# Two-layer transformer encoder with RMS norms, two attention types and MLPs

A Trainium2 kernel in Tile, and a series of changes to it. Each change is traced through the code, then its result is given.

The kernel keeps the residual of 256 tokens transposed in `xs` and streams weights from HBM in half units through `raw`, splitting each into F32R high and low parts so that the Tensor engine builds near-fp32 products in PSUM. Every fourth k step of a unit calls `tick`, which runs the tasks queued by `later`: norms, scores, softmax weights and value products fall between the projection matmuls. `finish_norm` sums `ssq` over partitions, computes 1/sqrt on Scalar and Vector with one correction step, and returns `along`, which broadcasts the result to all partitions. Heads computed before the norm is ready wait in `norm["waiting"]` with their `z` tiles held. Pools with fixed buffer counts per tag supply all tiles, and the framework derives the semaphores between engines from the reads and writes of each tile.

## The inputs

The reference program's inputs, by name, type and shape:

~~~text
x: float32 [1, 256, 2048]
attn_norm: float32 [2, 2048]
mlp_norm: float32 [2, 2048]
w_mlp_in: float32 [2, 2048, 8192]
w_mlp_out: float32 [2, 8192, 2048]
even_w_in: float32 [1, 2048, 6144]
even_rpb: float32 [1, 8, 15, 31]
even_w_out: float32 [1, 2048, 2048]
odd_w_qkv: float32 [1, 2048, 3072]
odd_sink: float32 [1, 16]
odd_w_out: float32 [1, 2048, 2048]
final_norm: float32 [2048]
~~~

## The kernel

This version passes the check below.

~~~python
from contextlib import ExitStack
import concourse.bass as bass
import concourse.tile as tile
from concourse import mybir
from concourse._compat import with_exitstack
F32 = mybir.dt.float32
F32R = mybir.dt.float32r
AF = mybir.ActivationFunctionType
ALU = mybir.AluOpType
AX = mybir.AxisListType
PSUM = bass.MemoryType.PSUM
P = 128
T = 256
D = 2048
KT = D // P
FF = 8192
NH = 16
NKV = 4
GRID = 64
NEG = -1e30
EPS = 1e-6
SCALE = 128.0 ** -0.5
TW = 384
HALF = KT // 2
LO_AT = 16
RAW_BUFS = 6
LATE = 12
PART_BUFS = 5
LAGS_0 = (5,4,3)
LAGS_1 = (4,5,3)
LAGS_END = (3,3,2)
def slopes(n):
    return [2.0 ** (-8.0 * (i + 1) / n) for i in range(n)]
@with_exitstack
def encoder(ctx: ExitStack, tc: tile.TileContext, a: dict, outT: bass.AP):
    nc = tc.nc
    const = ctx.enter_context(tc.tile_pool(name="const", bufs=1))
    raw = ctx.enter_context(tc.tile_pool(name="raw", bufs=RAW_BUFS))
    whi = ctx.enter_context(tc.tile_pool(name="whi", bufs=PART_BUFS))
    wlo = ctx.enter_context(tc.tile_pool(name="wlo", bufs=PART_BUFS))
    held_w = ctx.enter_context(tc.tile_pool(name="held_w", bufs=3))
    work = ctx.enter_context(tc.tile_pool(name="work", bufs=3))
    acc_ps = ctx.enter_context(tc.tile_pool(name="acc_ps", bufs=3, space=PSUM))
    aux_ps = ctx.enter_context(tc.tile_pool(name="aux_ps", bufs=1, space=PSUM))
    xs = const.tile([P, KT, T], F32, name="xs")
    u = const.tile([P, KT, 2, T], F32R, name="u")
    g = const.tile([P, 5, KT], F32, name="g")
    tabs = const.tile([P, 3, TW], F32, name="tabs")
    mask_a = const.tile([P, GRID], F32, name="mask_a")
    sink = const.tile([P, NH], F32, name="sink")
    sink_neg = const.tile([P, NH], F32, name="sink_neg")
    ident = const.tile([P, P], F32, name="ident")
    ones = const.tile([P, P], F32, name="ones")
    eps = const.tile([P, 1], F32, name="eps")
    ssq = const.tile([P, T], F32, name="ssq")
    rb = const.tile([P, T], F32, name="rb")
    rb2 = const.tile([P, T], F32, name="rb2")
    rcol = const.tile([P, 2], F32, name="rcol")
    warmed = const.tile([P, 1], F32, name="warmed")
    gate = const.tile([P, 1 + 32], F32, name="gate")
    nc.scalar.dma_start(g, a["gains"])
    nc.vector.memset(ones, 1.0)
    nc.vector.memset(eps, EPS)
    def warm(func, after):
        nc.scalar.activation(warmed, after, func)
    warm(AF.Sqrt, eps)
    def split(hi, lo, src):
        nc.scalar.activation(hi, src, AF.Copy)
        nc.vector.tensor_sub(lo, src, hi.bitcast(F32))
    AHEAD = 2
    pending = []
    loaded = []
    def need(units, held=0, flat=False):
        for i, src in enumerate(units):
            pending.extend([(src[:, :HALF, :], HALF, flat),
                            (src[:, HALF:, :], HALF - 2 if i < held else HALF, flat)])
    def part_rows(n, hi_pool=whi, lo_pool=wlo, tag=""):
        h = hi_pool.tile([P, n, P], F32R, name=tag + "h")
        l = lo_pool.tile([P, n * P + 64], F32R, name=tag + "l")
        return h, l[:, LO_AT:LO_AT + n * P].rearrange("p (k c) -> p k c", c=P)
    def load_halves(n):
        while pending and len(loaded) < n:
            src, n, flat = pending.pop(0)
            r = raw.tile([P, HALF, P], F32, name="r")
            nc.sync.dma_start(r, src)
            h, l = part_rows(HALF)
            if flat:
                h, l = (w.rearrange("p k c -> p (k c)") for w in (h, l))
                split(h, l, r.rearrange("p k c -> p (k c)"))
                loaded.append((h, l, None))
                continue
            split(h[:, :n, :], l[:, :n, :], r[:, :n, :])
            tiles = [(h[:, k, :], l[:, k, :]) for k in range(n)]
            if n < HALF:
                h, l = part_rows(2, held_w, held_w, "h")
                split(h, l, r[:, n:, :])
                tiles += [(h[:, k, :], l[:, k, :]) for k in range(2)]
            loaded.append((h, l, tiles))
    def take_half():
        load_halves(AHEAD + 1)
        return loaded.pop(0)
    def take_unit():
        return take_half()[2] + take_half()[2]
    now = [0]
    tasks = []
    def later(steps, fn):
        tasks.append((now[0] + steps, len(tasks), fn))
        tasks.sort(key=lambda t: t[0])
    def run_due():
        while tasks and tasks[0][0] <= now[0]:
            tasks.pop(0)[2]()
    def tick():
        now[0] += 1
        run_due()
    def finish_tasks():
        while tasks:
            now[0] = max(now[0], tasks[0][0])
            run_due()
    def k_range(ps, parts, act, ks, first=True, last=True, summed=False):
        for k in ks:
            h, l = parts[k]
            start, stop = first and k == 0, last and k == KT - 1
            if summed:
                nc.tensor.matmul(ps[:, :T], h, act[:, k, 0, :], start=start, stop=False)
                nc.tensor.matmul(ps[:, :T], h, act[:, k, 1, :], start=False, stop=False)
            else:
                nc.tensor.matmul(ps, h, act[:, k].rearrange("p a t -> p (a t)"),
                                 start=start, stop=False)
            nc.tensor.matmul(ps[:, :T], l, act[:, k, 0, :], start=False, stop=stop)
            if k % 4 == 3:
                tick()
    def score_bank():
        return aux_ps.tile([P, 2, T], F32, name="s_ps", bufs=2).rearrange("p a t -> p (a t)")
    def unit(done, act, srcs=1, summed=False, ps=None):
        if ps is None:
            ps = acc_ps.tile([P, 2 * T], F32, name="acc")
        for i in range(srcs):
            k_range(ps, take_unit(), act[:, i * KT:(i + 1) * KT], range(KT), i == 0, i == srcs - 1, summed)
        done(ps)
    def some_units(done, act):
        ps = [acc_ps.tile([P, 2 * T], F32, name="acc") for _ in done]
        parts = []
        for i in range(len(done)):
            parts.append(take_unit())
            if act is not u:
                assert heads_done >= set(range(KT - 2))
            k_range(ps[i], parts[i], act, range(KT - 2))
        if act is not u:
            finish_tasks()
        for i in range(len(done)):
            k_range(ps[i], parts[i], act, range(KT - 2, KT))
            done[i](ps[i])
    def joined(ps):
        t = work.tile([P, T], F32, name="t", bufs=2)
        nc.scalar.activation(t, ps[:, T:], AF.Copy)
        z = work.tile([P, T], F32, name="z", bufs=4)
        nc.vector.tensor_add(z, ps[:, :T], t)
        return z
    def gained(k, which, x=None):
        gk = g[:, which, k:k + 1]
        if x is None:
            x = xs[:, k, :]
        if which == 4:
            nc.scalar.activation(x, x, AF.Copy, scale=gk)
        else:
            nc.scalar.activation(u[:, k, 0, :], x, AF.Copy, scale=gk)
            nc.vector.scalar_tensor_tensor(u[:, k, 1, :], x, gk, u[:, k, 0, :].bitcast(F32),
                                           op0=ALU.mult, op1=ALU.subtract)
    def squares(k, x=None):
        if x is None:
            x = xs[:, k, :]
        if k == 0:
            nc.scalar.activation(ssq, x, AF.Square)
        else:
            sq = work.tile([P, T], F32, name="sq", bufs=2)
            nc.scalar.activation(sq, x, AF.Square)
            nc.vector.tensor_add(ssq, ssq, sq)
    norm = {"ready": False, "waiting": []}
    def finish_norm(last=None, to=None):
        ps = aux_ps.tile([P, 512], F32, name="m_ps", bufs=2)
        parts = [ssq] if last is None else [ssq, last]
        for j in range(2):
            for n, part in enumerate(parts):
                nc.tensor.matmul(ps[:, j:j + 1], part[:, j * P:(j + 1) * P], ones[:, 0:1],
                                 start=n == 0, stop=n == len(parts) - 1)
        r0, v, e = (work.tile([P, 2], F32, name=n, bufs=1) for n in ("r0", "v", "e"))
        nc.scalar.activation(r0, ps[:, :2], AF.Sqrt, bias=eps, scale=1.0 / D)
        nc.vector.tensor_scalar(v, ps[:, :2], 1.0 / D, EPS, op0=ALU.mult, op1=ALU.add)
        nc.vector.reciprocal(r0, r0)
        nc.vector.scalar_tensor_tensor(e, r0, -0.5, r0, op0=ALU.mult, op1=ALU.mult)
        nc.vector.tensor_mul(e, e, v)
        nc.vector.scalar_tensor_tensor(rcol, e, 1.5, r0, op0=ALU.add, op1=ALU.mult)
        diag = work.tile([P, 2, P], F32, name="diag", bufs=1)
        for j in range(2):
            nc.vector.tensor_scalar(diag[:, j, :], ident, rcol[:, j:j + 1], None, op0=ALU.mult)
        def along():
            out = aux_ps.tile([P, 512], F32, name="m_ps", bufs=2)
            nc.tensor.matmul(out[:, :T], ones, diag.rearrange("p j t -> p (j t)"), start=True, stop=True)
            to(out[:, :T])
        return along
    def norm_for_heads():
        def to(r):
            nc.vector.tensor_copy(rb, r)
            norm["ready"] = True
            while norm["waiting"]:
                norm["waiting"].pop(0)()
        later(2, finish_norm(to=to))
        warm(AF.Exp, rcol[:, 0:1])
    def norm_for_mlp():
        def to(r):
            nc.scalar.activation(rb2, r, AF.Square)
        later(2, finish_norm(to=to))
        norm["ready"] = False
    def head_parts(pool, name, bufs, scale, keep):
        def done(ps):
            z = joined(ps)
            def rest():
                nc.vector.scalar_tensor_tensor(z, z, scale, rb, op0=ALU.mult, op1=ALU.mult)
                w = pool.tile([P, 2, T], F32R, name=name, bufs=bufs)
                split(w[:, 0, :], w[:, 1, :], z)
                keep.append(w)
            if norm["ready"]:
                rest()
            else:
                norm["waiting"].append(rest)
        return done
    def value_products(ps, k, h, l):
        for j in range(2):
            js = slice(j * P, (j + 1) * P)
            out = ps[:, j * T:(j + 1) * T].rearrange("p (a c) -> p a c", a=2)
            for n, (x, y) in enumerate(((0, h), (0, l), (1, h))):
                nc.tensor.matmul(out, u[:, k, x, js], y, start=k == 0 and j == 0 and n == 0,
                                 stop=k == KT - 1 and n == 2, skip_group_check=True)
    def value_pair(pool, keep):
        ps = acc_ps.tile([P, 2 * T], F32, name="acc")
        for half in range(2):
            parts = [take_half()[:2] for _ in range(2)]
            for kk in range(HALF):
                h, l = (w[:, (kk % 4) * T:(kk % 4 + 1) * T].rearrange("p (a c) -> p a c", a=2)
                        for w in parts[kk // 4])
                value_products(ps, half * HALF + kk, h, l)
                if kk % 2 == 1:
                    tick()
        keep_values(pool, keep, ps)
    def keep_values(pool, keep, ps):
        assert norm["ready"]
        ps = ps.rearrange("p (a t) -> p a t", a=2)
        w = pool.tile([P, 2, 2, T], F32R, name="v", bufs=1)
        for j in range(2):
            nc.scalar.activation(w[:, 0, j, :], ps[:, j, :], AF.Copy, scale=rcol[:, j:j + 1])
            nc.vector.scalar_tensor_tensor(w[:, 1, j, :], ps[:, j, :], rcol[:, j:j + 1],
                                           w[:, 0, j, :].bitcast(F32), op0=ALU.mult, op1=ALU.subtract)
        keep.append(w)
    def attend(pool, o, head, q, k, v, side, biases, lags, sunk=False):
        def scores():
            if not q or not k:
                later(1, scores)
                return
            qh, kh, bias = q[0], k[0], biases()
            s_ps = aux_ps.tile([P, 2, T], F32, name="s_ps", bufs=2)
            for i in range(2):
                qs = slice(i * P, (i + 1) * P)
                for n, (x, y) in enumerate(((0, 0), (0, 1), (1, 0))):
                    nc.tensor.matmul(s_ps[:, i, :], qh[:, x, qs], kh[:, y, :], start=n == 0, stop=n == 2)
            s = pool.tile([P, 2, T], F32, name="s", bufs=2)
            st = pool.tile([P, 8], F32, name="st", bufs=4)
            rd = pool.tile([P, 2], F32, name="rd", bufs=4)
            for i in range(2):
                nc.vector.tensor_tensor_reduce(s[:, i, :], s_ps[:, i, :], bias[i], -1.0, 3e38,
                                               ALU.add, ALU.min, st[:, i:i + 1])
            nm, den = st[:, 0:2], st[:, 2:4]
            if sunk:
                nc.vector.tensor_scalar(nm, nm, sink_neg[:, head:head + 1], None, op0=ALU.min)
            for i in range(2):
                nc.scalar.activation(s[:, i, :], s[:, i, :], AF.Exp, bias=st[:, i:i + 1], scale=-1.0,
                                     accum_out=st[:, 2 + i:3 + i])
            if sunk:
                nc.scalar.activation(st[:, 6:8], nm, AF.Exp, bias=sink[:, head:head + 1])
                nc.vector.tensor_add(den, den, st[:, 6:8])
            nc.vector.reciprocal(rd, den)
            for i in range(2):
                nc.vector.tensor_scalar(s[:, i, :], s[:, i, :], rd[:, i:i + 1], None, op0=ALU.mult)
            later(lags[1], lambda: weights(s))
        def weights(s):
            p_ps = aux_ps.tile([P, 2, T], F32, name="p_ps", bufs=1)
            for j in range(2):
                for i in range(2):
                    nc.tensor.transpose(p_ps[:, j, i * P:(i + 1) * P], s[:, i, j * P:(j + 1) * P], ident)
            pt = pool.tile([P, 2, 2, T], F32R, name="pt", bufs=2)
            split(pt[:, 0], pt[:, 1], p_ps)
            state["pt"] = pt
            state["at"] = now[0]
            try_values()
        def try_values():
            if not v or now[0] < state["at"] + lags[2]:
                later(1, try_values)
            else:
                values()
        def values():
            pt, vv = state["pt"], v[0]
            o_ps = aux_ps.tile([P, 512], F32, name="m_ps", bufs=2)
            n = 0
            for j in range(2):
                for x, y in ((0, 0), (0, 1), (1, 0)):
                    nc.tensor.matmul(o_ps[:, :T], vv[:, x, j, side * P:(side + 1) * P], pt[:, y, j, :],
                                     start=n == 0, stop=n == 5)
                    n += 1
            split(o[:, head, 0, :], o[:, head, 1, :], o_ps[:, :T])
            heads_done.add(head)
        state = {}
        later(lags[0], scores)
    heads_done = set()
    def project_out(o, which):
        def done(c):
            def fn(ps):
                z = joined(ps)
                nc.vector.tensor_add(xs[:, c, :], xs[:, c, :], z)
                gained(c, which)
                squares(c)
            return fn
        some_units([done(c) for c in range(3)], o)
        heads_done.clear()
        for c in range(3, KT):
            unit(done(c), o, ps=score_bank() if c == 3 else None)
            if c == 8:
                warm(AF.Sqrt, ssq[:, 0:1])
    def toeplitz(pool, slope, which):
        def fn():
            t = pool.tile([P, TW], F32, name="toep", bufs=2)
            made = nc.vector.scalar_tensor_tensor(t, tabs[:, 0, :], -slope, tabs[:, which, :],
                                                  op0=ALU.mult, op1=ALU.add)
            if which == 1:
                tc.keep_in_program_order(made)
            return [t[:, P - P * i:P - P * i + T] for i in range(2)]
        return fn
    def mlp(layer, which_next):
        with tc.tile_pool(name=f"mlp{layer}", bufs=1) as pool:
            for b in range(2):
                hid = pool.tile([P, 2 * KT, 2, T], F32R, name="hid")
                def hidden(j):
                    def fn(ps):
                        z = joined(ps)
                        nc.vector.scalar_tensor_tensor(z, z, 0.0, z, op0=ALU.max, op1=ALU.mult)
                        split(hid[:, j, 0, :], hid[:, j, 1, :], z)
                    return fn
                def added(c, final):
                    def fn(ps):
                        if final:
                            last_added(ps)
                            return
                        z = joined(ps)
                        y = work.tile([P, T], F32, name="y", bufs=1)
                        nc.vector.tensor_mul(y, z, rb2)
                        nc.vector.tensor_add(xs[:, c, :], xs[:, c, :], y)
                        if b == 1:
                            if which_next == 4:
                                squares(c)
                                gained(c, which_next)
                            else:
                                gained(c, which_next)
                                squares(c)
                    return fn
                if b == 0:
                    some_units([hidden(0), hidden(1)], u)
                    later(2, norm_for_mlp)
                for j in range(2 if b == 0 else 0, 2 * KT):
                    unit(hidden(j), u)
                for c in range(KT):
                    final = which_next == 4 and b == 1 and c == KT - 1
                    unit(added(c, final), hid, srcs=2, summed=final)
    w0, w1 = a["even_w_in"], a["odd_w_qkv"]
    for p in range(1, 8):
        base = 2 * p if p < 4 else 24 + 2 * (p - 4)
        for i in range(2):
            need([w0[base + i], w0[base + 8 + i]])
        need([a["even_w_v"][p, i] for i in range(2)], flat=True)
    need([a["even_w_out"][c] for c in range(KT)], 3)
    def mlp_units(layer):
        for b in range(2):
            need([a["w_mlp_in"][layer, b * 2 * KT + j] for j in range(2 * KT)],
                 2 if b == 0 else 0)
            need([a["w_mlp_out"][layer, b, c, i] for c in range(KT) for i in range(2)])
    mlp_units(0)
    for p in range(2):
        need([w1[NH + 2 * p + i] for i in range(2)], 2 if p == 0 else 0)
        need([a["odd_w_v"][p, i] for i in range(2)], flat=True)
        need([w1[8 * p + i] for i in range(8)])
    need([a["odd_w_out"][c] for c in range(KT)], 3)
    mlp_units(1)
    wps = aux_ps.tile([P, 512], F32, name="m_ps", bufs=2)
    for _ in range(10):
        nc.tensor.matmul(wps[:, :P], ones, ones, start=True, stop=True)
    packs = []
    for k in range(KT):
        r = raw.tile([P, HALF, P], F32, name="r")
        nc.sync.dma_start(r, a["start"][k])
        packs.append(r)
    sps = [acc_ps.tile([P, 2 * T], F32, name="acc") for _ in range(2)]
    sps += [score_bank() for _ in range(2)]
    vps = aux_ps.tile([P, 2, T], F32, name="p_ps", bufs=1).rearrange("p a t -> p (a t)")
    for k in range(KT):
        r = packs[k]
        x = r[:, :2, :].rearrange("p a c -> p (a c)")
        gained(k, 0, x)
        h, l = (w[:, :6, :] for w in part_rows(HALF))
        split(h, l, r[:, 2:, :])
        squares(k, x)
        if k == LATE:
            opened = nc.gpsimd.tensor_copy(gate[:, 0:1], r[:, 0, 0:1]).ins
        for i in range(4):
            nc.tensor.matmul(sps[i], h[:, i, :], u[:, k].rearrange("p a t -> p (a t)"), start=k == 0, stop=False)
            nc.tensor.matmul(sps[i][:, :T], l[:, i, :], u[:, k, 0, :], start=False, stop=k == KT - 1)
        value_products(vps, k, h[:, 4:, :], l[:, 4:, :])
    with tc.issue_after(opened):
        nc.gpsimd.dma_start(ident, a["ident"])
        nc.gpsimd.dma_start(mask_a, a["mask_a"])
    later(1, norm_for_heads)
    with tc.tile_pool(name="attn0", bufs=1) as pool:
        o = pool.tile([P, NH, 2, T], F32R, name="o")
        sl = slopes(8)
        def grid_bias(h):
            def fn():
                rel = rels[h]
                return [rel[:, 2 - 2 * i:6 - 2 * i, :].rearrange("p j c -> p (j c)") for i in range(2)]
            return fn
        rels = []
        def make_grid_bias(h):
            rel = pool.tile([P, 6, GRID], F32, name="rel", bufs=4)
            nc.gpsimd.dma_start(rel, a["rpb"][h])
            nc.gpsimd.tensor_tensor(rel, rel, mask_a[:, None, :].to_broadcast([P, 6, GRID]), op=ALU.add)
            rels.append(rel)
        with tc.issue_after(opened):
            for h in range(2):
                make_grid_bias(h)
            nc.gpsimd.dma_start(tabs, a["tabs"])
            nc.gpsimd.dma_start(sink, a["sink"].partition_broadcast(P))
            nc.gpsimd.tensor_scalar(sink_neg, sink, -1.0, None, op0=ALU.mult)
        def bias_of(h):
            return grid_bias(h) if h < 8 else toeplitz(pool, sl[h - 8], 1)
        q, k, v = [[], []], [[], []], []
        load_halves(1)
        for i in range(2):
            for j, (dst, name, sc) in enumerate(((q, "q", SCALE), (k, "k", 1.0))):
                head_parts(pool, name, 2, sc, dst[i])(sps[2 * i + j])
            load_halves(2)
            attend(pool, o, i, q[i], k[i], v, i, bias_of(i), (LAGS_0[0] + 4 * i,) + LAGS_0[1:])
        norm["waiting"].append(lambda v=v: keep_values(pool, v, vps))
        for p in range(1, 8):
            for h in range(2 * p, 2 * p + 2):
                if h < 8:
                    make_grid_bias(h)
            if p < 5:
                ks = slice(4 * p - 4, 4 * p)
                nc.sync.dma_start(xs[:, ks, :], a["xT"][:, ks, :])
            q, k, v = [[], []], [[], []], []
            for i in range(2):
                for j, (dst, name, sc) in enumerate(((q, "q", SCALE), (k, "k", 1.0))):
                    unit(head_parts(pool, name, 2, sc, dst[i]), u)
                h = 2 * p + i
                attend(pool, o, h, q[i], k[i], v, i, bias_of(h), LAGS_0)
            value_pair(pool, v)
        project_out(o, 1)
        finish_tasks()
    mlp(0, 2)
    with tc.tile_pool(name="attn1", bufs=1) as pool:
        o = pool.tile([P, NH, 2, T], F32R, name="o")
        sl = slopes(16)
        for p in range(2):
            k, v = [[], []], []
            done = [head_parts(pool, "k", 2, 1.0, k[i]) for i in range(2)]
            if p == 0:
                some_units(done, u)
                later(2, norm_for_heads)
            else:
                for i in range(2):
                    unit(done[i], u)
            value_pair(pool, v)
            for i in range(8):
                h = 8 * p + i
                q = []
                unit(head_parts(pool, "q", 2, SCALE, q), u)
                attend(pool, o, h, q, k[i // 4], v, i // 4, toeplitz(pool, sl[h], 2),
                       LAGS_1 if h < NH - 3 else LAGS_END, True)
        project_out(o, 3)
        finish_tasks()
    last_sq = work.tile([P, T + 56], F32, name="last_sq", bufs=1)[:, :T]
    def last_added(ps):
        y = work.tile([P, T], F32, name="y", bufs=1)
        for j in range(2):
            js = slice(j * P, (j + 1) * P)
            nc.vector.tensor_mul(y[:, js], ps[:, js], rb2[:, js])
            nc.vector.tensor_add(xs[:, KT - 1, js], xs[:, KT - 1, js], y[:, js])
            nc.scalar.activation(last_sq[:, js], xs[:, KT - 1, js], AF.Square)
        gained(KT - 1, 4)
    mlp(1, 4)
    def to(r):
        for k0, k1 in ((0, 1), (1, 2)) + tuple((k, k + 2) for k in range(2, KT, 2)):
            ks = slice(k0, k1)
            nc.vector.tensor_mul(xs[:, ks, :], xs[:, ks, :], r[:, None, :].to_broadcast([P, k1 - k0, T]))
            nc.sync.dma_start(outT[:, ks, :], xs[:, ks, :])
    finish_norm(last_sq, to)()
def _tables(np):
    d = np.abs(np.arange(P)[:, None] - np.arange(TW)[None, :] + P)
    count = (d <= 64).astype(np.int64) + (d % 4 == 0) + (d % 16 == 0)
    tabs = np.zeros((P, 3, TW), np.float32)
    tabs[:, 0] = d
    tabs[:, 1] = np.where(count > 0, np.log(np.maximum(count, 1)), NEG)
    tabs[:, 2] = np.where(d <= 128, 0.0, NEG)
    c = np.arange(P) % GRID
    start = np.clip(c - 8, 0, GRID - 16)
    col = np.arange(GRID)[None, :]
    inside = (col >= start[:, None]) & (col < start[:, None] + 16)
    return tabs, np.where(inside, 0.0, NEG).astype(np.float32)
def _grid_biases(np, rpb):
    r, c, j, i = np.ix_(range(2), range(GRID), range(6), range(GRID))
    rows, cols = np.broadcast_arrays(5 - r + j, 15 - c + i)
    at = rows * 31 + cols
    return rpb.reshape(rpb.shape[0], -1)[:, np.clip(at, 0, 464)].reshape(-1, P, 6, GRID)
def _units(np, w):
    k, n = w.shape
    return np.ascontiguousarray(w.reshape(k // P, P, n // P, P).transpose(2, 1, 0, 3))
def _value_units(np, w):
    k, n = w.shape
    return np.ascontiguousarray(
        w.reshape(2, KT // 2, P, n // T, T).transpose(3, 0, 2, 1, 4).reshape(n // T, 2, P, KT, P))
def kernel(**inputs):
    import numpy as np
    import concourse.bacc as bacc
    from concourse.bass_utils import run_bass_kernel_spmd
    x = {k: np.asarray(v) for k, v in inputs.items()}
    tabs, mask_a = _tables(np)
    gains = np.concatenate([np.stack([x["attn_norm"][i], x["mlp_norm"][i]]) for i in range(2)]
                           + [x["final_norm"][None]])
    w_in = x["even_w_in"][0].reshape(KT, P, -1)
    xT = np.ascontiguousarray(x["x"][0].T).reshape(KT, P, T)
    host = {
        "start": np.concatenate([xT] + [w_in[:, :, c:c + n] for c, n in
                                        ((0, P), (1024, P), (P, P), (1024 + P, P), (2048, T))],
                                axis=2).reshape(KT, P, HALF, P),
        "xT": xT.transpose(1, 0, 2),
        "gains": gains.reshape(5, KT, P).transpose(2, 0, 1),
        "tabs": tabs,
        "mask_a": mask_a,
        "ident": np.eye(P, dtype=np.float32),
        "rpb": _grid_biases(np, x["even_rpb"][0]),
        "sink": x["odd_sink"][0],
        "even_w_in": _units(np, x["even_w_in"][0]),
        "even_w_v": np.concatenate([_value_units(np, x["even_w_in"][0][:, c:c + 1024]) for c in (2048, 5120)]),
        "odd_w_v": _value_units(np, x["odd_w_qkv"][0][:, 2560:]),
        "even_w_out": _units(np, x["even_w_out"][0]),
        "odd_w_qkv": _units(np, x["odd_w_qkv"][0]),
        "odd_w_out": _units(np, x["odd_w_out"][0]),
        "w_mlp_in": np.stack([_units(np, x["w_mlp_in"][i]) for i in range(2)]),
        "w_mlp_out": np.ascontiguousarray(
            x["w_mlp_out"].reshape(2, 2, 2, KT, P, KT, P).transpose(0, 1, 5, 2, 4, 3, 6)),
    }
    nc = bacc.Bacc("TRN2", target_bir_lowering=False, num_devices=1)
    arrays, args = {}, {}
    for name, v in host.items():
        v = np.ascontiguousarray(v)
        arrays[f"in_{name}"] = v
        args[name] = nc.dram_tensor(f"in_{name}", v.shape, mybir.dt.from_np(v.dtype), kind="ExternalInput").ap()
    outT = nc.dram_tensor("outT", (P, KT, T), F32, kind="ExternalOutput").ap()
    with tile.TileContext(nc) as tc:
        encoder(tc, args, outT)
    r = run_bass_kernel_spmd(nc, [arrays], core_ids=[0])
    got = r.results[0]["outT"]
    return np.ascontiguousarray(got.transpose(1, 0, 2).reshape(1, D, T).transpose(0, 2, 1))
~~~

## The check

Each version is built for the chip and then run in the instruction-level simulator with its race detector on. The run must end, and the outputs must be finite and agree with the reference within bounds. A version can fail by a data race (a PSUM bank conflict among them), a semaphore race, a deadlock, NaN or inf, wrong values, a read of memory that it has not written, or a refusal by the build. The simulator fills memory that was never written with NaN and refuses most reads of bytes that still belong to an earlier tile. Tile gives a tile its slot at its first write; tiles of one tag take their slots in the order in which the code first writes them, while other ready work may be reordered; a deadlock over slots is found when the kernel is built.

## Change 1, to the kernel above

~~~diff
--- before.py
+++ after.py
@@ -179,10 +179,10 @@
     def finish_norm(last=None, to=None):
         ps = aux_ps.tile([P, 512], F32, name="m_ps", bufs=2)
         parts = [ssq] if last is None else [ssq, last]
-        for j in range(2):
-            for n, part in enumerate(parts):
+        for n, part in enumerate(parts):
+            for j in range(2):
                 nc.tensor.matmul(ps[:, j:j + 1], part[:, j * P:(j + 1) * P], ones[:, 0:1],
-                                 start=n == 0, stop=n == len(parts) - 1)
+                                 start=n == 0 and j == 0, stop=n == len(parts) - 1, skip_group_check=True)
         r0, v, e = (work.tile([P, 2], F32, name=n, bufs=1) for n in ("r0", "v", "e"))
         nc.scalar.activation(r0, ps[:, :2], AF.Sqrt, bias=eps, scale=1.0 / D)
         nc.vector.tensor_scalar(v, ps[:, :2], 1.0 / D, EPS, op0=ALU.mult, op1=ALU.add)
~~~

In `finish_norm` the loop over `parts` becomes the outer one, only the first matmul into `ps` keeps `start`, and the group check is skipped. Two things are to be checked: whether the first matmul into column 1 of `ps` overwrites whatever its bank held before, and whether with `last_sq` as second part each column ends as the sum of both parts.

`ps` is a [P, 512] F32 tile, 2 KiB per partition, so it fills one PSUM bank. `part[:, j * P:(j + 1) * P]` as stationary operand gives 128 output partitions, all four quadrants, and one column per matmul. Only n = 0, j = 0 carries `start`. The Trainium skill, on its PSUM page, states that such a matmul clears the written-bits of the whole bank on the quadrants it writes, beyond its own column. The matmul at n = 0, j = 1 therefore finds column 1's bit clear and overwrites the stale bytes.

With `last_sq` the order is (0,0), (0,1), (1,0), (1,1). All four write one tile, so their order is kept, and matmuls finish in program order. At n = 1 the bits of both columns are set and no further `start` has cleared them, so each column adds the second part to the first. Without `last` only the first two matmuls exist.

`r0` and `v` read `ps[:, :2]` behind the last of these writes, so both columns hold complete sums.

Verdict: it passes the check.

Result: the version passed the check.

## Change 2, on top of change 1

~~~diff
--- before.py
+++ after.py
@@ -51,6 +51,7 @@
     sink_neg = const.tile([P, NH], F32, name="sink_neg")
     ident = const.tile([P, P], F32, name="ident")
     ones = const.tile([P, P], F32, name="ones")
+    ones_r = const.tile([P, P], F32R, name="ones_r")
     eps = const.tile([P, 1], F32, name="eps")
     ssq = const.tile([P, T], F32, name="ssq")
     rb = const.tile([P, T], F32, name="rb")
@@ -63,7 +64,8 @@
     nc.vector.memset(eps, EPS)
     def warm(func, after):
         nc.scalar.activation(warmed, after, func)
-    warm(AF.Sqrt, eps)
+    warm(AF.Exp, eps)
+    nc.vector.tensor_copy(ones_r, ones)
     def split(hi, lo, src):
         nc.scalar.activation(hi, src, AF.Copy)
         nc.vector.tensor_sub(lo, src, hi.bitcast(F32))
@@ -184,18 +186,29 @@
                 nc.tensor.matmul(ps[:, j:j + 1], part[:, j * P:(j + 1) * P], ones[:, 0:1],
                                  start=n == 0 and j == 0, stop=n == len(parts) - 1, skip_group_check=True)
         r0, v, e = (work.tile([P, 2], F32, name=n, bufs=1) for n in ("r0", "v", "e"))
-        nc.scalar.activation(r0, ps[:, :2], AF.Sqrt, bias=eps, scale=1.0 / D)
         nc.vector.tensor_scalar(v, ps[:, :2], 1.0 / D, EPS, op0=ALU.mult, op1=ALU.add)
-        nc.vector.reciprocal(r0, r0)
+        nc.vector.tensor_scalar(r0, v, -0.5, None, op0=ALU.mult)
         nc.vector.scalar_tensor_tensor(e, r0, -0.5, r0, op0=ALU.mult, op1=ALU.mult)
         nc.vector.tensor_mul(e, e, v)
         nc.vector.scalar_tensor_tensor(rcol, e, 1.5, r0, op0=ALU.add, op1=ALU.mult)
-        diag = work.tile([P, 2, P], F32, name="diag", bufs=1)
-        for j in range(2):
-            nc.vector.tensor_scalar(diag[:, j, :], ident, rcol[:, j:j + 1], None, op0=ALU.mult)
+        if last is None:
+            hi = work.tile([P, 2], F32R, name="v", bufs=1)
+            lo = work.tile([P, 2], F32R, name="e", bufs=1)
+            nc.vector.tensor_copy(hi, rcol)
+            nc.vector.tensor_sub(lo, rcol, hi.bitcast(F32))
+            parts = [x.bitcast(F32) for x in (hi, lo)]
+            diag = work.tile([P, 2, 2, P], F32R, name="diag", bufs=1)
+        else:
+            parts = [rcol]
+            diag = work.tile([P, 1, 2, P], F32, name="diag", bufs=1)
+        for n, part in enumerate(parts):
+            for j in range(2):
+                nc.vector.tensor_scalar(diag[:, n, j, :], ident, part[:, j:j + 1], None, op0=ALU.mult)
         def along():
             out = aux_ps.tile([P, 512], F32, name="m_ps", bufs=2)
-            nc.tensor.matmul(out[:, :T], ones, diag.rearrange("p j t -> p (j t)"), start=True, stop=True)
+            for n in range(len(parts)):
+                nc.tensor.matmul(out[:, :T], ones_r if last is None else ones,
+                                 diag[:, n].rearrange("p j t -> p (j t)"), start=n == 0, stop=n == len(parts) - 1)
             to(out[:, :T])
         return along
     def norm_for_heads():
@@ -205,11 +218,17 @@
             while norm["waiting"]:
                 norm["waiting"].pop(0)()
         later(2, finish_norm(to=to))
-        warm(AF.Exp, rcol[:, 0:1])
     def norm_for_mlp():
-        def to(r):
-            nc.scalar.activation(rb2, r, AF.Square)
-        later(2, finish_norm(to=to))
+        hi = work.tile([P, T], F32R, name="t", bufs=2)
+        lo = work.tile([P, T], F32R, name="sq", bufs=2)
+        split(hi, lo, ssq)
+        def along():
+            ps = aux_ps.tile([P, 512], F32, name="m_ps", bufs=2)
+            nc.tensor.matmul(ps[:, :T], ones_r, hi, start=True, stop=False)
+            nc.tensor.matmul(ps[:, :T], ones_r, lo, start=False, stop=True)
+            nc.vector.tensor_scalar(rb2, ps[:, :T], 1.0 / D, EPS, op0=ALU.mult, op1=ALU.add)
+            nc.vector.reciprocal(rb2, rb2)
+        later(2, along)
         norm["ready"] = False
     def head_parts(pool, name, bufs, scale, keep):
         def done(ps):
@@ -322,8 +341,6 @@
         heads_done.clear()
         for c in range(3, KT):
             unit(done(c), o, ps=score_bank() if c == 3 else None)
-            if c == 8:
-                warm(AF.Sqrt, ssq[:, 0:1])
     def toeplitz(pool, slope, which):
         def fn():
             t = pool.tile([P, TW], F32, name="toep", bufs=2)
~~~

`finish_norm` computes `r0` on the Vector engine and broadcasts `rcol` through F32R halves, `norm_for_mlp` builds `rb2` straight from `ssq`, and the Sqrt warm-ups go. Two things are to be checked: whether `hi` and `lo` under tags `t` and `sq` keep their slots until `along` reads them without blocking `joined`, and whether `r0` approximates 1/sqrt(`v`) where the correction through `e` starts.

`hi` takes one of two 1 KiB buffers of tag `t`, `lo` one of two of `sq`. `norm_for_mlp` runs at the second tick of the unit for `hidden(2)`, k = 7, and `along` at its fourth, k = 15, before `done(ps)` calls `joined`. No other `t` or `sq` tile is first written between them. The next `t` takes the buffer of `hidden(1)`; `hi`'s buffer is wanted next by `hidden(3)`, behind the matmuls of `along`. This place holds.

`nc.vector.tensor_scalar(r0, v, -0.5, None, op0=ALU.mult)` makes `r0` = -v/2. Then `e` becomes -v³/8 and `rcol` becomes -(v/2)(1.5 - v³/8): -0.69 at v = 1, where 1 is needed, and near v⁴/16 for large v.

Take v = 20 at layer 1. `rcol` is 9985 instead of 0.22, and `keep_values` scales the values by it. A unit-gain branch then adds about 4.5e4 to `xs`, a mean square of 2e9. The final call gives `rcol` near 1e36, still finite, but the product with `xs` in `to` is 4.5e40, above 3.4e38. `xs` overflows in its first slice.

Verdict: it produces NaN or inf.

Result: the version produced NaN or inf.

~~~text
NonfiniteError: xs_79 has 32750 nonfinite elements, 99.945068359375%
~~~

## Change 3, to the kernel above

~~~diff
--- before.py
+++ after.py
@@ -51,6 +51,7 @@
     sink_neg = const.tile([P, NH], F32, name="sink_neg")
     ident = const.tile([P, P], F32, name="ident")
     ones = const.tile([P, P], F32, name="ones")
+    ones_r = const.tile([P, P], F32R, name="ones_r")
     eps = const.tile([P, 1], F32, name="eps")
     ssq = const.tile([P, T], F32, name="ssq")
     rb = const.tile([P, T], F32, name="rb")
@@ -64,6 +65,7 @@
     def warm(func, after):
         nc.scalar.activation(warmed, after, func)
     warm(AF.Sqrt, eps)
+    nc.vector.tensor_copy(ones_r, ones)
     def split(hi, lo, src):
         nc.scalar.activation(hi, src, AF.Copy)
         nc.vector.tensor_sub(lo, src, hi.bitcast(F32))
@@ -204,12 +206,19 @@
             norm["ready"] = True
             while norm["waiting"]:
                 norm["waiting"].pop(0)()
-        later(2, finish_norm(to=to))
+        later(3, finish_norm(to=to))
         warm(AF.Exp, rcol[:, 0:1])
     def norm_for_mlp():
-        def to(r):
-            nc.scalar.activation(rb2, r, AF.Square)
-        later(2, finish_norm(to=to))
+        hi = work.tile([P, T], F32R, name="t", bufs=2)
+        lo = work.tile([P, T], F32R, name="sq", bufs=2)
+        split(hi, lo, ssq)
+        def along():
+            ps = aux_ps.tile([P, 512], F32, name="m_ps", bufs=2)
+            nc.tensor.matmul(ps[:, :T], ones_r, hi, start=True, stop=False)
+            nc.tensor.matmul(ps[:, :T], ones_r, lo, start=False, stop=True)
+            nc.vector.tensor_scalar(rb2, ps[:, :T], 1.0 / D, EPS, op0=ALU.mult, op1=ALU.add)
+            nc.vector.reciprocal(rb2, rb2)
+        later(2, along)
         norm["ready"] = False
     def head_parts(pool, name, bufs, scale, keep):
         def done(ps):
~~~

`norm_for_mlp` now sums F32R halves of `ssq` with `ones_r` and takes a reciprocal into `rb2`, and `norm_for_heads` waits three steps instead of two. Two things are to be checked: whether `rb` is ready before a fifth `z` needs a slot or `keep_values` asserts, and whether `hi` and `lo` under tags `t` and `sq` can hold their slots until `along` has read them.

In layer 0 four `z` tiles wait, one per `sps` bank, which fills tag `z` with its 4 buffers. `later(1, norm_for_heads)` is queued at step 0 and runs at step 1, so `along` is due at step 4. The first unit of p = 1 ticks at k = 3, 7, 11 and 15; step 4 is its last tick, inside `k_range`. There `to` writes `rb`, sets `norm["ready"]` and runs the four `rest` calls and `keep_values`. `done(ps)`, which asks for the fifth `z`, comes after. In layer 1 two `z` wait; `value_pair` ticks eight times, the norm starts at the second and `along` runs at the fifth, before `keep_values` asserts.

`norm_for_mlp` runs at k = 7 of the unit for `hidden(2)` and its `along` at k = 15, again before that unit's `joined`. Between them nothing else first writes a `t` or `sq` tile. `hi` reuses the buffer of `hidden(0)`, already consumed; the next `t` takes that of `hidden(1)`. `hidden(3)` is the next to need `hi`'s buffer, behind the matmuls that read it. `rb2` = 1/(ssq/D + EPS) equals the square of the norm factor.

Verdict: it passes the check.

Result: the version passed the check.

## Change 4, on top of change 1

~~~diff
--- before.py
+++ after.py
@@ -184,9 +184,8 @@
                 nc.tensor.matmul(ps[:, j:j + 1], part[:, j * P:(j + 1) * P], ones[:, 0:1],
                                  start=n == 0 and j == 0, stop=n == len(parts) - 1, skip_group_check=True)
         r0, v, e = (work.tile([P, 2], F32, name=n, bufs=1) for n in ("r0", "v", "e"))
-        nc.scalar.activation(r0, ps[:, :2], AF.Sqrt, bias=eps, scale=1.0 / D)
         nc.vector.tensor_scalar(v, ps[:, :2], 1.0 / D, EPS, op0=ALU.mult, op1=ALU.add)
-        nc.vector.reciprocal(r0, r0)
+        nc.vector.tensor_scalar(r0, v, -0.5, None, op0=ALU.mult)
         nc.vector.scalar_tensor_tensor(e, r0, -0.5, r0, op0=ALU.mult, op1=ALU.mult)
         nc.vector.tensor_mul(e, e, v)
         nc.vector.scalar_tensor_tensor(rcol, e, 1.5, r0, op0=ALU.add, op1=ALU.mult)
~~~

`finish_norm` drops the Sqrt activation and the reciprocal and computes `r0` from `v` with one Vector `tensor_scalar`. Two things are to be checked: whether `r0` is close enough to 1/sqrt(`v`) for the single correction through `e` to give `rcol`, and whether `v` is complete before `r0` reads it, now that it is the only reader of `ps`.

`r0` is written by `nc.vector.tensor_scalar(r0, v, -0.5, None, op0=ALU.mult)`, a product: `r0` = -v/2. The correction converges only from a start near 1/sqrt(v). Here it gives `e` = -v³/8 and `rcol` = -(v/2)(1.5 - v³/8). At v = 1 that is -0.69 instead of 1, and for large v it grows as v⁴/16 instead of falling.

`v` is written by a Vector instruction from `ps[:, :2]` behind both matmul columns, and `r0` reads the tile `v`, an ordinary write-to-read dependency that the framework orders with a semaphore. `ps` is freed after that single reader. This place holds.

The first decides. `norm_for_mlp` squares the broadcast into `rb2`. With v = 12, `rcol` is 1287 and `rb2` 1.66e6 where 0.083 is right, so the MLP branch added to `xs` is 2e7 times too large and a unit mean square becomes 4e14. In the next `finish_norm`, `v` and `r0` still fit fp32 and -0.5·r0² is -2e28, but `nc.vector.tensor_mul(e, e, v)` reaches -8e42, beyond 3.4e38. `e` becomes infinite.

Verdict: it produces NaN or inf.

Result: the version produced NaN or inf.

~~~text
NonfiniteError: e_11097 has 250 nonfinite elements, 97.65625%
~~~

## Change 5, on top of change 3

~~~diff
--- before.py
+++ after.py
@@ -181,10 +181,10 @@
     def finish_norm(last=None, to=None):
         ps = aux_ps.tile([P, 512], F32, name="m_ps", bufs=2)
         parts = [ssq] if last is None else [ssq, last]
-        for j in range(2):
-            for n, part in enumerate(parts):
+        for n, part in enumerate(parts):
+            for j in range(2):
                 nc.tensor.matmul(ps[:, j:j + 1], part[:, j * P:(j + 1) * P], ones[:, 0:1],
-                                 start=n == 0, stop=n == len(parts) - 1)
+                                 start=n == 0 and j == 0, stop=n == len(parts) - 1, skip_group_check=True)
         r0, v, e = (work.tile([P, 2], F32, name=n, bufs=1) for n in ("r0", "v", "e"))
         nc.scalar.activation(r0, ps[:, :2], AF.Sqrt, bias=eps, scale=1.0 / D)
         nc.vector.tensor_scalar(v, ps[:, :2], 1.0 / D, EPS, op0=ALU.mult, op1=ALU.add)
@@ -192,12 +192,24 @@
         nc.vector.scalar_tensor_tensor(e, r0, -0.5, r0, op0=ALU.mult, op1=ALU.mult)
         nc.vector.tensor_mul(e, e, v)
         nc.vector.scalar_tensor_tensor(rcol, e, 1.5, r0, op0=ALU.add, op1=ALU.mult)
-        diag = work.tile([P, 2, P], F32, name="diag", bufs=1)
-        for j in range(2):
-            nc.vector.tensor_scalar(diag[:, j, :], ident, rcol[:, j:j + 1], None, op0=ALU.mult)
+        if last is None:
+            hi = work.tile([P, 2], F32R, name="v", bufs=1)
+            lo = work.tile([P, 2], F32R, name="e", bufs=1)
+            nc.vector.tensor_copy(hi, rcol)
+            nc.vector.tensor_sub(lo, rcol, hi.bitcast(F32))
+            parts = [x.bitcast(F32) for x in (hi, lo)]
+            diag = work.tile([P, 2, 2, P], F32R, name="diag", bufs=1)
+        else:
+            parts = [rcol]
+            diag = work.tile([P, 1, 2, P], F32, name="diag", bufs=1)
+        for n, part in enumerate(parts):
+            for j in range(2):
+                nc.vector.tensor_scalar(diag[:, n, j, :], ident, part[:, j:j + 1], None, op0=ALU.mult)
         def along():
             out = aux_ps.tile([P, 512], F32, name="m_ps", bufs=2)
-            nc.tensor.matmul(out[:, :T], ones, diag.rearrange("p j t -> p (j t)"), start=True, stop=True)
+            for n in range(len(parts)):
+                nc.tensor.matmul(out[:, :T], ones_r if last is None else ones,
+                                 diag[:, n].rearrange("p j t -> p (j t)"), start=n == 0, stop=n == len(parts) - 1)
             to(out[:, :T])
         return along
     def norm_for_heads():
~~~

`finish_norm` starts its bank once for both columns and, without `last`, broadcasts `rcol` through F32R halves `hi` and `lo` against `ones_r`. Two things are to be checked: whether `hi` and `lo`, under tags `v` and `e` with one buffer each, get their slots only after the old tiles' last reads, and whether column 1 of `ps` overwrites stale data without its own `start`.

`v` is last read by `nc.vector.tensor_mul(e, e, v)`, and `e` by the `scalar_tensor_tensor` that writes `rcol`. `hi` is first written by `nc.vector.tensor_copy(hi, rcol)` and `lo` by `nc.vector.tensor_sub(lo, rcol, hi.bitcast(F32))`, both of which need `rcol`. Each single buffer is therefore free before its second tile asks for it, and no old reader waits on `hi` or `lo`. They are read only by the `tensor_sub` and the four `diag` writes of the same call, so the next call's `v` and `e` find the buffers released. The two matmuls against `ones_r`, `start` on n = 0 and `stop` on n = 1, add `hi` and `lo` back to `rcol`.

`ps` is a full 2 KiB bank and each matmul covers 128 partitions. The `start` at n = 0, j = 0 clears the written-bits of the bank on all four quadrants. Column 1 is then written with its bit clear and overwrites. For `last_sq` the n = 1 matmuls find both bits set and add, in program order on the Tensor engine, so both columns end complete.

Verdict: it passes the check.

Result: the version passed the check.

## Change 6, on top of change 5

~~~diff
--- before.py
+++ after.py
@@ -181,10 +181,10 @@
     def finish_norm(last=None, to=None):
         ps = aux_ps.tile([P, 512], F32, name="m_ps", bufs=2)
         parts = [ssq] if last is None else [ssq, last]
-        for n, part in enumerate(parts):
-            for j in range(2):
+        for j in range(2):
+            for n, part in enumerate(parts):
                 nc.tensor.matmul(ps[:, j:j + 1], part[:, j * P:(j + 1) * P], ones[:, 0:1],
-                                 start=n == 0 and j == 0, stop=n == len(parts) - 1, skip_group_check=True)
+                                 start=n == 0, stop=n == len(parts) - 1)
         r0, v, e = (work.tile([P, 2], F32, name=n, bufs=1) for n in ("r0", "v", "e"))
         nc.scalar.activation(r0, ps[:, :2], AF.Sqrt, bias=eps, scale=1.0 / D)
         nc.vector.tensor_scalar(v, ps[:, :2], 1.0 / D, EPS, op0=ALU.mult, op1=ALU.add)
@@ -218,19 +218,12 @@
             norm["ready"] = True
             while norm["waiting"]:
                 norm["waiting"].pop(0)()
-        later(3, finish_norm(to=to))
+        later(2, finish_norm(to=to))
         warm(AF.Exp, rcol[:, 0:1])
     def norm_for_mlp():
-        hi = work.tile([P, T], F32R, name="t", bufs=2)
-        lo = work.tile([P, T], F32R, name="sq", bufs=2)
-        split(hi, lo, ssq)
-        def along():
-            ps = aux_ps.tile([P, 512], F32, name="m_ps", bufs=2)
-            nc.tensor.matmul(ps[:, :T], ones_r, hi, start=True, stop=False)
-            nc.tensor.matmul(ps[:, :T], ones_r, lo, start=False, stop=True)
-            nc.vector.tensor_scalar(rb2, ps[:, :T], 1.0 / D, EPS, op0=ALU.mult, op1=ALU.add)
-            nc.vector.reciprocal(rb2, rb2)
-        later(2, along)
+        def to(r):
+            nc.scalar.activation(rb2, r, AF.Square)
+        later(2, finish_norm(to=to))
         norm["ready"] = False
     def head_parts(pool, name, bufs, scale, keep):
         def done(ps):
~~~

This change restores the per-column accumulation order in `finish_norm`, the two-step delay in `norm_for_heads` and the squared `rb2` in `norm_for_mlp`, and keeps the F32R broadcast. Two things are to be checked: whether column 0 of `ps` keeps its finished sum when column 1 issues its own `start`, and whether `rb2`, squared from the broadcast of `hi` and `lo`, is written before `added` reads it.

With two parts the matmuls into `ps` run (j=0,n=0), (j=0,n=1), (j=1,n=0), (j=1,n=1). Column 0 has its full sum after the second. The third carries `start` on the same bank. The Trainium skill's PSUM page says that this clears bits, not data, and that bytes the matmul does not write keep their values. No later matmul of the call writes column 0, so its cleared bit is never consulted, and the fourth adds to column 1 alone. With one part each column has a single starting matmul.

`norm_for_mlp` runs at k = 7 of the unit for `hidden(2)`, and `along` two ticks later at k = 15. `last` is None, so `out` sums `ones_r` times the `hi` and `lo` diagonals, giving `rcol` for each token on every partition, and `to` squares it into `rb2`. `added` first reads `rb2` after all 32 hidden units of b = 0, long behind that write in the code, and the framework orders the read on it. `hi` and `lo` take the `v` and `e` buffers after those tiles' last reads.

Verdict: it passes the check.

Result: the version passed the check.

## Change 7, on top of change 5

~~~diff
--- before.py
+++ after.py
@@ -64,7 +64,7 @@
     nc.vector.memset(eps, EPS)
     def warm(func, after):
         nc.scalar.activation(warmed, after, func)
-    warm(AF.Sqrt, eps)
+    warm(AF.Exp, eps)
     nc.vector.tensor_copy(ones_r, ones)
     def split(hi, lo, src):
         nc.scalar.activation(hi, src, AF.Copy)
@@ -218,8 +218,7 @@
             norm["ready"] = True
             while norm["waiting"]:
                 norm["waiting"].pop(0)()
-        later(3, finish_norm(to=to))
-        warm(AF.Exp, rcol[:, 0:1])
+        later(2, finish_norm(to=to))
     def norm_for_mlp():
         hi = work.tile([P, T], F32R, name="t", bufs=2)
         lo = work.tile([P, T], F32R, name="sq", bufs=2)
@@ -343,8 +342,6 @@
         heads_done.clear()
         for c in range(3, KT):
             unit(done(c), o, ps=score_bank() if c == 3 else None)
-            if c == 8:
-                warm(AF.Sqrt, ssq[:, 0:1])
     def toeplitz(pool, slope, which):
         def fn():
             t = pool.tile([P, TW], F32, name="toep", bufs=2)
~~~

The opening warm-up becomes Exp, the later Exp and Sqrt warm-ups are removed, and `norm_for_heads` schedules `along` after two steps instead of three. Two things are to be checked: whether the Sqrt in `finish_norm` and the Exp in `scores` give right values without a preceding `warm`, and whether `diag` is ordered before the matmuls of `along` at the shorter delay.

`warm` writes only `warmed`, a [P, 1] tile that no instruction reads, so its calls carry no value into the computation. The Sqrt in `finish_norm` reads `ps[:, :2]` and `eps`; the Exps in `scores` read `s`, `st` and `sink`. Neither reads anything a warm-up wrote. The Trainium skill's ScalarE page states that a compiler pass puts a table load before every activation that needs one, so a missing warm-up moves the load's time and leaves the function intact. `norm_for_mlp` writes `rb2` with Vector instructions and needs no Sqrt.

`diag` is written by four Vector `tensor_scalar` instructions when `norm_for_heads` runs. `along` is recorded two steps later and its matmuls read `diag[:, n]`, a write-to-read dependency that the framework guards with a semaphore whatever the step count.

Step 1 plus 2 is 3 in layer 0. The fifth `z` is asked for after step 4, so the four waiting `z` tiles are consumed first. In layer 1 `along` runs at the fourth of `value_pair`'s eight ticks, ahead of the assert in `keep_values`.

Verdict: it passes the check.

Result: the version passed the check.

## Change 8, on top of change 5

~~~diff
--- before.py
+++ after.py
@@ -64,7 +64,7 @@
     nc.vector.memset(eps, EPS)
     def warm(func, after):
         nc.scalar.activation(warmed, after, func)
-    warm(AF.Sqrt, eps)
+    warm(AF.Exp, eps)
     nc.vector.tensor_copy(ones_r, ones)
     def split(hi, lo, src):
         nc.scalar.activation(hi, src, AF.Copy)
@@ -186,9 +186,8 @@
                 nc.tensor.matmul(ps[:, j:j + 1], part[:, j * P:(j + 1) * P], ones[:, 0:1],
                                  start=n == 0 and j == 0, stop=n == len(parts) - 1, skip_group_check=True)
         r0, v, e = (work.tile([P, 2], F32, name=n, bufs=1) for n in ("r0", "v", "e"))
-        nc.scalar.activation(r0, ps[:, :2], AF.Sqrt, bias=eps, scale=1.0 / D)
         nc.vector.tensor_scalar(v, ps[:, :2], 1.0 / D, EPS, op0=ALU.mult, op1=ALU.add)
-        nc.vector.reciprocal(r0, r0)
+        nc.vector.tensor_scalar(r0, v, -0.5, None, op0=ALU.mult)
         nc.vector.scalar_tensor_tensor(e, r0, -0.5, r0, op0=ALU.mult, op1=ALU.mult)
         nc.vector.tensor_mul(e, e, v)
         nc.vector.scalar_tensor_tensor(rcol, e, 1.5, r0, op0=ALU.add, op1=ALU.mult)
@@ -218,7 +217,7 @@
             norm["ready"] = True
             while norm["waiting"]:
                 norm["waiting"].pop(0)()
-        later(3, finish_norm(to=to))
+        later(2, finish_norm(to=to))
         warm(AF.Exp, rcol[:, 0:1])
     def norm_for_mlp():
         hi = work.tile([P, T], F32R, name="t", bufs=2)
@@ -343,8 +342,6 @@
         heads_done.clear()
         for c in range(3, KT):
             unit(done(c), o, ps=score_bank() if c == 3 else None)
-            if c == 8:
-                warm(AF.Sqrt, ssq[:, 0:1])
     def toeplitz(pool, slope, which):
         def fn():
             t = pool.tile([P, TW], F32, name="toep", bufs=2)
~~~

`finish_norm` computes `r0` from `v` with a Vector `tensor_scalar` in place of Sqrt and reciprocal, the Sqrt warm-ups go, and `norm_for_heads` waits two steps. Two things are to be checked: whether `r0` approximates 1/sqrt(`v`) well enough for the correction through `e`, and whether `rb` and `rcol` are written before `rest` and `keep_values` read them at the shorter delay.

`r0` is now `v` multiplied by -0.5. The correction then yields `e` = -v³/8 and `rcol` = -(v/2)(1.5 - v³/8). At v = 1 this is -0.69, with the wrong sign; at v = 6.3 it is 93.7 where 0.4 is right; at v = 20 it is 9985. The single step cannot recover from a start that is not near 1/sqrt(v).

`norm_for_heads` runs at step 1 in layer 0 and `along` at step 3, one tick before the unit's `done(ps)` wants a fifth `z`. In layer 1 they run at the second and fourth of `value_pair`'s eight ticks. `rb` and `rcol` are written before `rest` and `keep_values` in both, so the delay holds.

The first place breaks. `warm(AF.Exp, rcol[:, 0:1])` follows `finish_norm` directly and takes Exp of the factor of tokens 0 to 127. Exp leaves fp32 above 88.7, which `rcol` passes from v = 6.3. At layer 1, `ssq` sums the squares of the residual, which by then holds its attention and MLP branches; at v = 20 Exp of 9985 is infinite. `warmed` has no reader, but the same `rcol` scales every value.

Verdict: it produces NaN or inf.

Result: the version produced NaN or inf.

~~~text
NonfiniteError: dt.float32@rcol_93_set:[[2, 128], [1, 1]]_acted has 128 nonfinite elements, 100%
~~~
